# A change to a kernel

A Trainium2 kernel in raw Bass. Each change is traced through the code before it is run; then its result is given, and at the end why.

## The inputs

From the reference program:

~~~python
D_MODEL = 1024
BATCH = 1
SEQ = 512
DEPTH = 2
DEC_BATCH = 8
DEC_SEQ = 8
PAST_LEN = 2048
PAGE_SIZE = 128
N_MIXERS = 2
N_MLSTM = (DEPTH + 1) // 2
N_SWA = DEPTH // 2
MLSTM_HEADS = 4
MLSTM_DV = D_MODEL // MLSTM_HEADS
MLSTM_DK = MLSTM_DV // 2
MLSTM_CHUNK = 64
SWA_HEAD_DIM = 64
SWA_HEADS = D_MODEL // SWA_HEAD_DIM
SWA_KV_HEADS = 4
SWA_GROUP = SWA_HEADS // SWA_KV_HEADS
WINDOW = 128
ROT_DIM = SWA_HEAD_DIM // 4
ROPE_THETA = 500000.0
D_FF = 2816
CONV_W = 3
EPS = 1e-6
kernel_name = 'hybrid_mlstm_swa_convglu_step'
_drawn_inputs = setup_inputs
def setup_inputs(seed: int = 0) -> dict:
    key = jax.random.key(seed)
    ks = jax.random.split(key, 24)
    f32 = jnp.float32
    nrm = lambda k, shape, s: jax.random.normal(k, shape, f32) * s
    w_buf = min(WINDOW, PAST_LEN)
    mlstm_in_width = 2 * MLSTM_HEADS * MLSTM_DK + 2 * MLSTM_HEADS * MLSTM_DV + 2 * MLSTM_HEADS
    swa_in_width = (SWA_HEADS + 2 * SWA_KV_HEADS) * SWA_HEAD_DIM
    b_gates = jnp.concatenate([
        nrm(ks[0], (N_MLSTM, MLSTM_HEADS), 0.1),
        3.0 + nrm(ks[1], (N_MLSTM, MLSTM_HEADS), 0.1)], axis=-1)
    return {
        'x_prompt': nrm(ks[2], (BATCH, SEQ, D_MODEL), 1.0),
        'x_sample': nrm(ks[3], (DEC_BATCH, DEC_SEQ, D_MODEL), 1.0),
        'state_mlstm_C': nrm(ks[4], (N_MLSTM, DEC_BATCH, MLSTM_HEADS, MLSTM_DK, MLSTM_DV), 0.1),
        'state_mlstm_n': nrm(ks[5], (N_MLSTM, DEC_BATCH, MLSTM_HEADS, MLSTM_DK), 0.5),
        'state_mlstm_m': nrm(ks[6], (N_MLSTM, DEC_BATCH, MLSTM_HEADS), 1.0),
        'cache_swa_k': nrm(ks[7], (N_SWA, DEC_BATCH, w_buf, SWA_KV_HEADS, SWA_HEAD_DIM), 1.0),
        'cache_swa_v': nrm(ks[8], (N_SWA, DEC_BATCH, w_buf, SWA_KV_HEADS, SWA_HEAD_DIM), 1.0),
        'state_ffn_conv': nrm(ks[9], (DEPTH, DEC_BATCH, CONV_W - 1, D_FF), 1.0),
        'norm_mix': 1.0 + nrm(ks[10], (DEPTH, D_MODEL), 0.02),
        'norm_ffn': 1.0 + nrm(ks[11], (DEPTH, D_MODEL), 0.02),
        'w_mlstm_in': nrm(ks[12], (N_MLSTM, D_MODEL, mlstm_in_width), D_MODEL ** -0.5),
        'b_mlstm_gates': b_gates,
        'mlstm_head_norm': 1.0 + nrm(ks[13], (N_MLSTM, MLSTM_HEADS * MLSTM_DV), 0.02),
        'w_mlstm_out': nrm(ks[14], (N_MLSTM, MLSTM_HEADS * MLSTM_DV, D_MODEL), (MLSTM_HEADS * MLSTM_DV) ** -0.5),
        'w_swa_qkv': nrm(ks[15], (N_SWA, D_MODEL, swa_in_width), D_MODEL ** -0.5),
        'swa_q_norm': 1.0 + nrm(ks[16], (N_SWA, SWA_HEAD_DIM), 0.02),
        'swa_k_norm': 1.0 + nrm(ks[17], (N_SWA, SWA_HEAD_DIM), 0.02),
        'swa_sinks': nrm(ks[18], (N_SWA, SWA_HEADS), 0.5),
        'w_swa_out': nrm(ks[19], (N_SWA, SWA_HEADS * SWA_HEAD_DIM, D_MODEL), (SWA_HEADS * SWA_HEAD_DIM) ** -0.5),
        'w_ffn_up': nrm(ks[20], (DEPTH, D_MODEL, 2 * D_FF), D_MODEL ** -0.5),
        'ffn_conv_w': nrm(ks[21], (DEPTH, CONV_W, D_FF), CONV_W ** -0.5),
        'ffn_conv_b': nrm(ks[22], (DEPTH, D_FF), 0.02),
        'w_ffn_down': nrm(ks[23], (DEPTH, D_FF, D_MODEL), D_FF ** -0.5),
    }
def setup_inputs(seed=0):
    import zlib
    import numpy as np
    out = dict(_drawn_inputs(seed))
    spreads = {}
    factors = {'mlstm_head_norm': 4.544,
     'swa_q_norm': 8.0,
     'swa_k_norm': 2.834,
     'swa_sinks': 64.0,
     'ffn_conv_b': 4.068}
    for name, (base, spread) in spreads.items():
        noise = np.random.default_rng([zlib.crc32(name.encode()), seed]).standard_normal(out[name].shape)
        drawn = base * np.exp(spread * noise) if base else spread * noise
        out[name] = __import__('jax').numpy.asarray(drawn.astype(out[name].dtype))
    for name, factor in factors.items():
        out[name] = (out[name] * factor).astype(out[name].dtype)
    return out
~~~

## The kernel

This version passes the check below. Parts that the changes do not touch are left out, as marked.

~~~python
import concourse.bass as bass
from concourse import mybir
from contextlib import ExitStack
D = 1024
SEQ = 512
NB, TB = 8, 8
NS = NB * TB
T = SEQ + NS
HALF = T // 2
KD = D // 128
FF = 2816
KF = FF // 128
TT = 5
ROWS = [128, 128, 128, 128, NS]
MH, DK, DV = 4, 128, 256
AH, KVH, HD = 16, 4, 64
WIN = 128
PAST = 2048
EPS = 1e-6
WSCALE = 64.0
NEG = -1.0e30
KEYS = WIN + NS
RING = 4
GC = 2 + SEQ + NB * (2 + TB)
CC = GC - 2
NCO = 2 + NB * 2
RW = SEQ - 128 + NS
SEGS = [("qk", 8), ("v", 8), ("o", 8), ("mout", 8), ("up0", 44), ("down0", 32),
# ... lines 29 to 34 left out
UNITS = _n
DOWN_K = [6, 6, 5, 5]
CONST = [("ident", 128), ("ones", 128), ("eps", 1), ("sel", 4 * 128), ("cmask", 128), ("bmask", NS), ("blk", NB),
# ... lines 38 to 40 left out
COFF = {}
# ... lines 42 to 45 left out
NCONST = _n
NKEPT = COFF["pmask"][0]
NMASK = COFF["keep"][0] - NKEPT
NFIRST = COFF["sel"][0]
def build(nc, I, O):
    f32, f16, bf16 = mybir.dt.float32, mybir.dt.float16, mybir.dt.bfloat16
    ALU, ACT, AX = mybir.AluOpType, mybir.ActivationFunctionType, mybir.AxisListType
    ctx = ExitStack()
    with ctx:
        ctx.enter_context(nc.allow_non_contiguous_dma(reason="small state vectors"))
        def sb(name, shape, dt=f32, into=ctx):
            return into.enter_context(nc.sbuf_tensor(name, shape, dt))
        def sem(name):
            return ctx.enter_context(nc.semaphore(name))
        C = sb("C", [128, NKEPT])
# ... lines 61 to 73 left out
        def const(name, rows=128):
            a, b = COFF[name]
            return C[0:rows, a:b]
        ident, ones, eps = const("ident"), const("ones"), const("eps")
        ph = ExitStack()
# ... lines 79 to 83 left out
        ph = ExitStack()
# ... lines 85 to 92 left out
        R = sb("R", [4, T + RW], into=ph)
# ... lines 94 to 101 left out
        FG = sb("FG", [4, T], into=early)
        GL = sb("GL", [4, T], into=early)
        GA2 = sb("GA2", [4, T], into=early)
        GM = sb("GM", [4, T], into=early)
        LI = sb("LI", [4, T], into=early)
        GB = sb("GB", [4, T], into=early)
        WS = sb("WS", [4, T], into=early)
# ... lines 109 to 134 left out
        ph = ExitStack()
# ... lines 136 to 141 left out
        Kc = sb("Kc", [128, NB, 256], into=ph)
        Vc = sb("Vc", [128, NB, 256], into=ph)
        KcT = sb("KcT", [128, 2, NB, 128], into=ph)
        qw = sb("qw", [128, 2, HD], into=ph)
        sinkb = sb("sinkb", [128, AH], into=ph)
        nsinkb = sb("nsinkb", [128, AH], into=ph)
        sinkr = sb("sinkr", [128, 1], into=ph)
        nsinkr = sb("nsinkr", [128, 1], into=ph)
        qwT = sb("qwT", [128, 1], into=ph)
        osb = sb("osb", [128, 4, HD], into=ph)
        rt = sb("rt", [128, 4, TT, 64], into=ph)
        rss = sb("rss", [128, TT, 8], into=ph)
        P = sb("P", [128, 2, 1024], into=ph)
        masks = P[:, :, :].rearrange("p a b -> p (a b)")[:, 0:NMASK]
        PT = sb("PT", [128, 2, 2, 512], into=ph)
        st = sb("st", [128, 2, 6, 4], into=ph)
        ph.close()
        ph = ExitStack()
        hH = sb("hH", [128, KF, T], f16, into=ph)
        hL = sb("hL", [128, KF, T], f16, into=ph)
        G = sb("G", [128, 2, GC], into=ph)
        acc = sb("acc", [128, 2, GC], into=ph)
        h32 = sb("h32", [128, 2, T], into=ph)
        crow = sb("crow", [NCO, 2, FF], into=ph)
        ytok = sb("ytok", [128, TT, D], into=ph)
        ph.close()
        PS = ctx.enter_context(nc.psum_tensor("PS", [128, 8, 512], f32))
        def pair(p):
            return PS[:, 2 * p:2 * p + 2, 0:HALF]
        def halves(ap):
            return ap.rearrange("p (a b) -> p a b", a=2)
        dI, dC, dMask = sem("dI"), sem("dC"), sem("dMask")
        dX = [sem(f"dX{tt}") for tt in range(TT)]
# ... lines 175 to 183 left out
        def link(which, eng, ins):
            s = {"A": chA, "V": chV}[which]
            chains[which] += 1
            ins.then_inc(s, 1)
            eng.wait_ge(s, chains[which])
# ... lines 189 to 196 left out
        asem = {s: sem("attn_" + s) for s in ("rss", "rs", "rope", "tr", "trA", "trV", "s", "m", "e", "p", "t",
                                              "ptA", "ptV", "o", "os", "ob", "oh", "ol", "cz", "kz")}
# ... lines 199 to 208 left out
        def unit(name, i, u):
            n0 = SEG0[name]
            return n0 + 4 * i + u, u % RING, n0 // RING + i + u // RING
        def ahead(n):
            return n[0] + RING, n[1], n[2] + 1
        def split_act(act, n):
            num, slot, turn = n
            act.wait_ge(staged[slot], (turn + 1) * 16)
            if not (isinstance(num, int) and num < RING):
                act.wait_ge(unit_used, num - (RING - 1))
            nc.scalar.activation(wH[:, slot, :], stage[:, slot, :], ACT.Copy, scale=WSCALE).then_inc(hi_ready, 1)
        def split_dve(dve, n):
            num, slot, turn = n
            dve.wait_ge(hi_ready, num + 1)
            nc.vector.scalar_tensor_tensor(out=wL[:, slot, :], in0=stage[:, slot, :], scalar=WSCALE,
                                           in1=wH[:, slot, :], op0=ALU.mult,
                                           op1=ALU.subtract).then_inc(lo_ready, 1)
        THREE = [(0, 0), (0, 1), (1, 0)]
        def normed(b, k):
            return (hnH, hnL)[b][:, k, :]
        def gated(b, k):
            return (hmH, hmL)[b][:, k, :] if k < 6 else (hnH, hnL)[b][:, k, :]
        def hidden(b, k):
            return (hH, hL)[b][:, k, :]
        def fm_unit(pe, n, ks, xs, out, first, last, k_wait=None):
            num, slot, _ = n
            pe.wait_ge(lo_ready, num + 1)
            w = (wH, wL)
            for j, k in enumerate(ks):
                if k_wait is not None:
                    k_wait(k)
                for a, b in THREE:
                    for hf in range(2):
                        m = nc.tensor.matmul(out[:, hf, :], w[a][:, slot, 128 * j:128 * (j + 1)],
                                             xs(b, k)[:, HALF * hf:HALF * (hf + 1)],
                                             start=(first and j == 0 and (a, b) == THREE[0]),
                                             stop=(last and j == len(ks) - 1 and (a, b) == THREE[2]))
            m.then_inc(unit_used, 1)
        def pe_fm_seg(pe, name, ready, bank_wait=None, xs=normed):
            with pe.Fori(0, 2) as i:
                for u in range(4):
                    if bank_wait is not None:
                        bank_wait(u)
                    pe.wait_ge(free[name], 4 * i + u + 1)
                    fm_unit(pe, unit(name, i, u), range(KD), xs, pair(u), True, True,
                            k_wait=ready if u == 0 else None)
# ... lines 255 to 276 left out
        def tm_done(eng, name, c, tt):
            if tt < TT - 1:
                eng.wait_ge(tile_done[name], (TT - 1) * c + tt + 1)
            else:
                eng.wait_ge(unit_used, SEG0[name] + 4 * c + 4)
        def pe_norm(pe, i, summed, count):
            pe.wait_ge(summed, count)
            for hf in range(2):
                m = nc.tensor.matmul(PS[:, 6 + hf, 0:HALF], ones, sqsum[:, HALF * hf:HALF * (hf + 1)],
                                     start=True, stop=True)
            m.then_inc(nrm["ps"], 1)
        def act_norm(act, i):
            act.preload_act_table_set("natural_log_exp_and_others")
            act.wait_ge(nrm["ps"], i + 1)
            link("A", act, nc.scalar.activation(halves(rstd[:, :]), pair(3), ACT.Ln, bias=eps, scale=1.0 / D))
            nc.scalar.activation(rstd[:, :], rstd[:, :], ACT.Exp, scale=-0.5).then_inc(nrm["rs"], 1)
            for k in range(KD):
                act.wait_ge(nrm["tmp"], KD * i + k + 1)
                nc.scalar.activation(hnH[:, k, :], ntmp[:, k % 2, :], ACT.Copy).then_inc(nrm["hi"], 1)
        def dve_norm(dve, i, row):
            dve.wait_ge(nrm["rs"], i + 1)
            def low(k):
                dve.wait_ge(nrm["hi"], KD * i + k + 1)
                nc.vector.tensor_tensor(hnL[:, k, :], ntmp[:, k % 2, :], hnH[:, k, :],
                                        ALU.subtract).then_inc(nrm["lo"], 1)
# ... lines 302 to 310 left out
        def residual(dve, name, m, p):
            sx, ss = res[name]
            nc.vector.scalar_tensor_tensor(out=halves(xT[:, m, :]), in0=pair(p), scalar=1.0 / WSCALE,
                                           in1=halves(xT[:, m, :]), op0=ALU.mult, op1=ALU.add).then_inc(sx, 1)
            dve.wait_ge(sx, m + 1)
            nc.vector.tensor_tensor(sq[:, :], xT[:, m, :], xT[:, m, :], ALU.mult).then_inc(free[name], 1)
            dve.wait_ge(free[name], m + 1 + (4 if name in ("mout", "sout") else 2))
            nc.vector.tensor_tensor(sqsum[:, :], sqsum[:, :], sq[:, :], ALU.add).then_inc(ss, 1)
            dve.wait_ge(ss, m + 1)
        def dve_fm_res(dve, name):
            link("V", dve, nc.vector.memset(sqsum[:, :], 0.0))
            with dve.Fori(0, 2) as it:
                for u in range(4):
                    n = unit(name, it, u)
                    dve.wait_ge(unit_used, n[0] + 1)
                    residual(dve, name, 4 * it + u, u)
                    split_dve(dve, ahead(n))
        def act_splits(act, name, iters):
            with act.Fori(0, iters) as it:
                for u in range(4):
                    split_act(act, ahead(unit(name, it, u)))
# ... lines 332 to 341 left out
            def two(i, name=down):
                for s in range(2):
                    pe.wait_ge(free[name], 2 * i + s + 1)
                    k0 = 0
                    for u in range(4):
                        n = SEG0[name] + 8 * i + 4 * s + u, u, None
                        fm_unit(pe, n, range(k0, k0 + DOWN_K[u]), hidden, pair(s), u == 0, u == 3,
                                k_wait=(lambda k: pe.wait_ge(f["hL"], k + 3)) if s == 0 else None)
                        k0 += DOWN_K[u]
# ... lines 351 to 378 left out
        def stripe(pe, m):
            pe.wait_ge(res["down1"][0], m + 1)
            if m >= 2:
                pe.wait_ge(yA, m - 1)
                pe.wait_ge(yV, m - 1)
            b = 4 + 2 * (m % 2)
            for tt in range(4):
                t = nc.tensor.transpose(PS[:, b, 128 * tt:128 * (tt + 1)], xT[:, m, 128 * tt:128 * (tt + 1)], ident)
            t = nc.tensor.transpose(PS[0:NS, b + 1, 0:128], xT[:, m, SEQ:T], ident)
            t.then_inc(ytr, 1)
        def act_stripe(act, m):
            act.wait_ge(ytr, m + 1)
            nc.scalar.activation(ytok[:, 0:4, 128 * m:128 * (m + 1)],
                                 PS[:, 4 + 2 * (m % 2), :].rearrange("p (a t) -> p a t", a=4), ACT.Copy).then_inc(yA, 1)
        def dve_stripe(dve, m):
            dve.wait_ge(ytr, m + 1)
            nc.vector.tensor_copy(ytok[0:NS, 4, 128 * m:128 * (m + 1)], PS[0:NS, 5 + 2 * (m % 2), 0:128]).then_inc(yV, 1)
# ... lines 396 to 438 left out
        def dve_ffn(dve, L):
# ... lines 440 to 471 left out
            def two(i, last):
                for s in range(2):
                    for u in range(4):
                        if last and s == 1:
                            break
                        v = 4 * s + u
                        split_dve(dve, (SEG0[down] + 8 * i + v + RING, u, None))
                    dve.wait_ge(unit_used, SEG0[down] + 8 * i + 4 * s + 4)
                    residual(dve, down, 2 * i + s, s)
            with dve.Fori(0, 3) as i:
                two(i, False)
            if L == 0:
                two(3, False)
                return
            for m in range(6):
                dve_stripe(dve, m)
# ... lines 488 to 505 left out
                        pff[:, t, 16 * L:16 * L + 16].rearrange("p (b c) -> p b c", c=2)).then_inc(f["hist"], 1)
                    pool.wait_ge(f["gate"], t + 3)
                    nc.gpsimd.tensor_copy(convO[:, L, t, 0:2], G[:, s, SEQ:SEQ + 2])
                    nc.gpsimd.tensor_copy(
                        convO[:, L, t, 2:NCO].rearrange("p (b c) -> p b c", c=2),
                        G[:, s, 2 + SEQ:GC].rearrange("p (b c) -> p b c", c=2 + TB)[:, :, TB:TB + 2]) \
                        .then_inc(f["tail"], 1)
                    pool.wait_ge(f["tail"], t + 1)
        wcol = [0, 512, 896, 1152]
        MEMORY_BANKS = ((0, 2), (3, 7))
        QKV = (2, 0, 1)
        GROUPS = [("cache", i) for i in range(4)] + [("k", tt) for tt in range(TT)] \
            + [("q", (c, tt)) for c in range(2) for tt in range(TT)]
        BEFORE_UNIT = ((0, 1, 2), (3, 4, 5), (6, 7, 8), (9, 10, 11), (12, 13))
        BESIDE_ITEM = {5 + tt: 14 + tt for tt in range(TT)}
        ITEMS = [(n, J, hp) for J in range(2) for n in range(4) for hp in range(2)] + [(-1, s, 0) for s in range(2)]
        NI = len(ITEMS)
        ACT_PT = [sum(n != 0 for n, _, _ in ITEMS[:x + 1]) for x in range(NI)]
        def group_bank(g):
            return 5 + g % 3 if g < 14 else 7
        def before_group(g):
            return (g - 2 if g >= 3 else 0) if g < 14 else g
        def group_evac(act, g):
            kind, args = GROUPS[g]
            act.wait_ge(asem["tr"], g + 1)
            ps = PS[:, group_bank(g), :].rearrange("p (q t) -> p q t", q=4)
            if kind == "cache":
                J, b = divmod(4 * args, NB)
                m = nc.scalar.activation(KcT[:, J, b:b + 4, :], ps, ACT.Copy)
            elif kind == "q":
                c, tt = args
                if tt < 4:
                    m = nc.scalar.activation(qTT[:, c, :, 128 * tt:128 * (tt + 1)], ps, ACT.Copy, scale=qwT[:, 0:1])
                else:
                    m = nc.scalar.activation(qS[:, c, :, :].rearrange("p b (g t) -> p g b t", t=TB),
                                             ps[:, :, 0:NS].rearrange("p g (b t) -> p g b t", t=TB), ACT.Copy,
                                             scale=qwT[:, 0:1])
            else:
                m = nc.scalar.activation(kTT[:, :, 128 * args:128 * args + ROWS[args]], ps[:, 0:2, 0:ROWS[args]],
                                         ACT.Copy)
            m.then_inc(asem["trA"], 1)
        def score_banks(x):
            return 2 * (x % 2)
        def out_of(x):
            n, J, hp = ITEMS[x]
            if n >= 0:
                return (PS[:, 6, 0:256].rearrange("p (a q) -> p a q", a=2),
                        (lambda h: h[:, 4 * J + hp:4 * J + hp + 3:2, 128 * n:128 * (n + 1)]))
            return (PS[:, 6, 256:512].rearrange("p (i k t) -> p i k t", i=4, t=TB),
                    (lambda h: h[:, :, SEQ + 32 * J:SEQ + 32 * (J + 1)].rearrange("p k (i t) -> p i k t", t=TB)))
        @block.tensor
        def _(pe):
            def square_sums(tt):
                if tt % 2:
                    pe.wait_ge(xqV, tt // 2 + 1)
                else:
                    pe.wait_ge(xqA, tt // 2 + 1)
                lo, hi = 128 * tt, 128 * tt + ROWS[tt]
                for a, b in ((lo, min(hi, HALF)), (max(lo, HALF), hi)):
                    if a >= b:
                        continue
                    for k in range(KD):
                        m = nc.tensor.matmul(PS[:, 6 + a // HALF, a % HALF:a % HALF + b - a], ones, sq8[:, k, a:b],
                                             start=(k == 0), stop=(k == KD - 1), skip_group_check=True)
                return m
            pe.wait_ge(dI, 16)
            for tt in range(TT):
# ... lines 573 to 592 left out
            for k in range(KD):
                pe.wait_ge(nrm["lo"], k + 1)
                for a, b in THREE:
                    for hf in range(2):
                        m = nc.tensor.matmul(PS[0:64, 6 + hf, 0:HALF], (gwH, gwL)[a][:, k, :],
                                             (hnH, hnL)[b][:, k, HALF * hf:HALF * (hf + 1)],
                                             start=(k == 0 and (a, b) == THREE[0]),
                                             stop=(k == KD - 1 and (a, b) == THREE[2]))
            m.then_inc(gsem["ps"], 1)
            pe.wait_ge(par_in, 1)
# ... lines 603 to 617 left out
            def keys_turn(tt):
                if tt >= 2:
                    pe.wait_ge(gsem["kw"], tt - 1)
                r = ROWS[tt]
                for h in range(MH):
                    m = nc.tensor.transpose(PS[0:r, 6 + tt % 2, 128 * h:128 * (h + 1)],
                                            kT[:, h, 128 * tt:128 * tt + r], ident)
                m.then_inc(gsem["kt"], 1)
# ... lines 626 to 649 left out
            def gate_tile(t):
                if t == 0:
                    pe.wait_ge(hsem["nraw"], 2)
                elif t % 2:
                    pe.wait_ge(free["o"], t)
                else:
                    pe.wait_ge(hsem["f"], t // 2)
                fm_unit(pe, unit("o", t // 4, t % 4), range(KD), normed, pair(2), True, True)
# ... lines 658 to 693 left out
            def head_states(h):
                for i in range(4):
                    if i >= 2:
                        pe.wait_ge(hsem["c"], 4 * h + i - 1)
                    elif h:
                        pe.wait_ge(hsem["csi"], 2 * h)
                    nc.tensor.matmul(PS[:, 6 + i % 2, 0:DV + 1], kw[:, i, 128 * h:128 * (h + 1)], vM[:, i, h, :],
                                     start=True, stop=True).then_inc(hsem["u"], 1)
# ... lines 702 to 733 left out
            def head_samples(h, rnd):
                if rnd == 0:
                    pe.wait_ge(hsem["c"], 4 * h + 4)
                    pe.wait_ge(hsem["kwm"], h + 1)
                else:
                    pe.wait_ge(hsem["csi"], 2 * h + 1)
                for i in range(2):
                    for g in range(2):
                        b = 4 * g + 2 * rnd + i
                        m = nc.tensor.matmul(PS[:, 6 + g, 256 * i:256 * (i + 1)], kwm[32 * g:32 * (g + 1), b, :],
                                             vM[32 * g:32 * (g + 1), 4, h, 0:DV], start=True, stop=True)
                m.then_inc(hsem["cs"], 1)
            def head_turn(h):
                pe.wait_ge(hsem["f"], h + 1)
                if h + 1 < MH:
                    pe.wait_ge(hsem["w"], h + 2)
                    pe.wait_ge(hsem["q"], h + 2)
                for e in range(2):
                    for tt in range(4):
                        nc.tensor.transpose(PS[:, 2 * e, 128 * tt:128 * (tt + 1)], ftok[:, tt, 128 * e:128 * (e + 1)],
                                            ident)
                    m = nc.tensor.transpose(PS[:, 1, 128 * e:128 * (e + 1)], ftok[:, 4, 128 * e:128 * (e + 1)], ident)
                m.then_inc(hsem["t"], 1)
# ... lines 757 to 809 left out
            for c in range(3):
                for u in range(4):
# ... lines 812 to 816 left out
                    for tt in range(TT):
# ... lines 818 to 820 left out
                        for kk in range(2):
                            if c == 0 and tt == 0:
                                pe.wait_ge(nrm["lo"], KD * 2 + 2 * u + kk + 1)
                            for a, b in THREE:
                                m = nc.tensor.matmul(
                                    PS[0:rows, tt, :], (hnH, hnL)[b][:, 2 * u + kk, 128 * tt:128 * tt + rows],
                                    (wH, wL)[a][:, slot, 512 * kk:512 * (kk + 1)],
                                    start=(u == 0 and kk == 0 and (a, b) == THREE[0]),
                                    stop=(u == 3 and kk == 1 and (a, b) == THREE[2]))
                        if tt == TT - 1:
                            m.then_inc(unit_used, 1)
# ... lines 832 to 836 left out
            def scores(x):
                n, J, hp = ITEMS[x]
                if x >= 2:
                    pe.wait_ge(asem["e"], x - 1)
                else:
                    pe.wait_ge(free["qkv"], TT * 3 + 2 * x + 2)
                b0 = score_banks(x)
                if n >= 0:
                    pe.wait_ge(asem["trA"], 10 + n if J == 0 else 15 + n)
                    lo = 0 if n else 128
                    for p in range(2):
                        nc.tensor.matmul(PS[:, b0 + p, :].rearrange("p (g k) -> p g k", g=2)[:, :, lo:256], ident16[:, :],
                                         mask16[:, lo:256].unsqueeze(1).to_broadcast([128, 2, 256 - lo]),
                                         start=True, stop=False, skip_group_check=True)
                    for g in range(2):
                        for p in range(2):
                            m = nc.tensor.matmul(PS[:, b0 + p, 256 * g + lo:256 * (g + 1)],
                                                 qTT[64 * p:64 * p + 64, J, 2 * hp + g, 128 * n:128 * (n + 1)],
                                                 kTT[64 * p:64 * p + 64, J, 128 * (n - 1) + lo:128 * (n + 1)],
                                                 start=False, stop=(g == 1), skip_group_check=True)
                else:
                    pe.wait_ge(asem["trA"], 19)
                    for a in range(2):
                        nc.tensor.matmul(PS[:, b0 + a, 0:2 * KEYS], ident16[:, :],
                                         mask16[:, 256 + KEYS * (4 * J + 2 * a):256 + KEYS * (4 * J + 2 * a + 2)],
                                         start=True, stop=False, skip_group_check=True)
                    for i in range(4):
                        b, o = 4 * J + i, KEYS * (i % 2)
                        for c0, c1 in ((0, WIN), (WIN, KEYS)):
                            for kv in (0, 1, 2, 3):
                                Jk, p = divmod(kv, 2)
                                keys = KcT[64 * p:64 * p + 64, Jk, b, :] if c0 == 0 else kTT[64 * p:64 * p + 64, Jk, SEQ:T]
                                m = nc.tensor.matmul(PS[32 * kv:32 * kv + 32, b0 + i // 2, o + c0:o + c1],
                                                     qS[64 * p:64 * p + 64, Jk, b, :], keys,
                                                     start=False, stop=(c0 > 0), skip_group_check=True)
                m.then_inc(asem["s"], 1)
            def turn(x):
                n, J, hp = ITEMS[x]
                if n >= 0:
                    pe.wait_ge(asem["p"], x + 1)
                else:
                    pe.wait_ge(asem["e"], x + 1)
                if x:
                    if ACT_PT[x - 1]:
                        pe.wait_ge(asem["ptA"], ACT_PT[x - 1])
                    pe.wait_ge(asem["ptV"], x)
                else:
                    pe.wait_ge(asem["trA"], 14)
                if n >= 0:
                    for kb in ((0, 1) if n else (1,)):
                        for g in range(4):
                            m = nc.tensor.transpose(PS[:, 4 + kb, 128 * g:128 * (g + 1)],
                                                    P[:, x % 2, 256 * g + 128 * kb:256 * g + 128 * (kb + 1)], ident)
                else:
                    for i in range(4):
                        nc.tensor.transpose(PS[:, 4, 128 * i:128 * (i + 1)], P[:, x % 2, KEYS * i:KEYS * i + WIN], ident)
                    for i in range(4):
                        m = nc.tensor.transpose(PS[0:NS, 5, 128 * i:128 * (i + 1)],
                                                P[:, x % 2, KEYS * i + WIN:KEYS * (i + 1)], ident)
                m.then_inc(asem["t"], 1)
            def values(x):
                n, J, hp = ITEMS[x]
                if ACT_PT[x]:
                    pe.wait_ge(asem["ptA"], ACT_PT[x])
                pe.wait_ge(asem["ptV"], x + 1)
                if x:
                    pe.wait_ge(asem["ol"], x)
                if n >= 0:
                    kbs = (0, 1) if n else (1,)
                    for p in range(2):
                        for kb in kbs:
                            for r in range(2):
                                kv = 2 * J + p
                                m = nc.tensor.matmul(
                                    PS[64 * r:64 * r + 64, 6, 128 * p:128 * (p + 1)],
                                    qtok[:, n - 1 + kb, 1280 + 64 * kv:1280 + 64 * (kv + 1)],
                                    PT[:, x % 2, kb, 128 * (2 * p + r):128 * (2 * p + r + 1)],
                                    start=(kb == kbs[0]), stop=(kb == 1), skip_group_check=True)
                else:
                    for i in range(4):
                        for kb in range(2):
                            for kv in range(KVH):
                                c = slice(128 * i + 32 * kv, 128 * i + 32 * (kv + 1))
                                v = slice(64 * kv, 64 * (kv + 1))
                                if kb == 0:
                                    pt, val = PT[:, x % 2, 0, c], Vc[:, 4 * J + i, v]
                                else:
                                    pt, val = PT[0:NS, x % 2, 1, c], qtok[0:NS, 4, 1280 + 64 * kv:1280 + 64 * (kv + 1)]
                                m = nc.tensor.matmul(PS[32 * kv:32 * kv + 32, 6, 64 * i:64 * (i + 1)], pt, val,
                                                     start=(kb == 0), stop=(kb == 1), skip_group_check=True)
                m.then_inc(asem["o"], 1)
            def back(s):
                pe.wait_ge(asem["os"], s + 1)
                for i in range(4):
                    for r in range(2):
                        m = nc.tensor.matmul(
                            PS[64 * r:64 * r + 64, 6, 256 + 64 * i:256 + 64 * (i + 1)].rearrange("p (k t) -> p k t", t=TB),
                            osb[:, i, :], ident.rearrange("p (k r t) -> p r k t", r=2, t=TB)[:, r],
                            start=True, stop=True, skip_group_check=True)
                m.then_inc(asem["ob"], 1)
            scores(0)
            scores(1)
            for x in range(NI):
                if x in BESIDE_ITEM:
                    group(BESIDE_ITEM[x])
                if x + 2 < NI:
                    scores(x + 2)
                turn(x)
                if x:
                    values(x - 1)
                    if x == NI - 1:
                        back(0)
            values(NI - 1)
            back(1)
            pe.wait_ge(asem["ol"], NI)
            pe_fm_seg(pe, "sout", None)
            pe_norm(pe, 3, res["sout"][1], KD)
            pe.wait_ge(nrm["rs"], 4)
            pe_ffn(pe, 1)
        @block.scalar
        def _(act):
            act.sem_inc(free["qk"], 4)
            act.sem_inc(free["qkv"], TT)
            for L in range(2):
                act.sem_inc(ff[L]["gate"], 2)
            act.wait_ge(dI, 16)
            for tt in (0, 2, 4):
                act.wait_ge(x_tr, tt + 1)
                r = ROWS[tt]
# ... lines 966 to 1011 left out
            def gate_sigmoid(t):
                act.wait_ge(free["o"], t + 1)
                o = so[:, t % 4, :]
                link("A", act, nc.scalar.activation(o, o, ACT.Exp))
                link("A", act, nc.scalar.activation(o, o, ACT.Ln, bias=ones[:, 0:1]))
                nc.scalar.activation(o, o, ACT.Exp, scale=-1.0).then_inc(hsem["so"], 1)
                split_act(act, ahead(unit("o", t // 4, t % 4)))
            def head_exps(h):
                hb = h % 2
                act.wait_ge(hsem["d"], h + 1)
                if h >= 2:
                    act.wait_ge(hsem["num"], h - 1)
                for i in range(4):
                    m = nc.scalar.activation(w4[:, hb, 128 * i:128 * (i + 1)], PS[:, 0, 128 * i:128 * (i + 1)],
                                             ACT.Exp, bias=gcol[:, i, h:h + 1])
                m.then_inc(hsem["e"], 1)
            def head_high(h):
                for e in range(2):
                    act.wait_ge(hsem["g"], 2 * h + e + 1)
                    nc.scalar.activation(gated(0, 2 * h + e), hs[:, e, :], ACT.Copy).then_inc(hsem["hi"], 1)
            def num_of(tt):
                return PS[:, 3, 0:DV] if tt == 4 else PS[:, 4 + tt // 2, DV * (tt % 2):DV * (tt % 2 + 1)]
            act.wait_ge(gsem["m_out"], 32)
            for h in range(MH):
# ... lines 1036 to 1069 left out
            def rms(c):
                act.wait_ge(asem["rss"], c + 1)
                r = rss[:, :, 0:8 if c else 4]
                link("A", act, nc.scalar.activation(r, r, ACT.Ln, bias=eps, scale=1.0 / HD))
                nc.scalar.activation(r, r, ACT.Exp, scale=-0.5).then_inc(asem["rs"], 1)
            act.wait_ge(asem["cz"], 2)
            for c in range(3):
                for u in range(3):
# ... lines 1078 to 1080 left out
                    split_act(act, ahead(unit("qkv", c, u)))
                    if c and u == 0:
                        rms(c - 1)
                if c == 2:
# ... lines 1085 to 1087 left out
                for tt in range(TT):
                    tm_done(act, "qkv", c, tt)
                    r = ROWS[tt]
                    src, dst = PS[0:r, tt, :], qtok[0:r, tt, 512 * QKV[c]:512 * (QKV[c] + 1)]
                    nc.scalar.activation(sqx[0:r, tt, 0:normed_cols], src[:, 0:normed_cols], ACT.Square, scale=1.0 / WSCALE)
                    if c:
                        src = src.rearrange("p (a g d) -> p a g d", a=2, d=HD)
                        dst = dst.rearrange("p (g a d) -> p a g d", a=2, d=HD)
                    nc.scalar.activation(dst, src, ACT.Copy, scale=1.0 / WSCALE).then_inc(free["qkv"], 1)
                split_act(act, ahead(unit("qkv", c, 3)))
            for g in BEFORE_UNIT[4]:
                group_evac(act, g)
            def exps(x):
                n, J, hp = ITEMS[x]
                act.wait_ge(asem["m"], x + 1)
                s = st[:, x % 2]
                src = PS[:, score_banks(x):score_banks(x) + 2, :].rearrange("p a b -> p (a b)")
                for g in range(4):
                    if n >= 0:
                        lo = 0 if n else 128
                        o, i = P[:, x % 2, 256 * g + lo:256 * (g + 1)], src[:, 256 * g + lo:256 * (g + 1)]
                    else:
                        c0 = 512 * (g // 2) + KEYS * (g % 2)
                        o, i = P[:, x % 2, KEYS * g:KEYS * (g + 1)], src[:, c0:c0 + KEYS]
                    nc.scalar.activation(o, i, ACT.Exp, bias=s[:, 2, g:g + 1], scale=HD ** -0.5, accum_out=s[:, 4, g:g + 1])
                nc.scalar.activation(s[:, 5, :], s[:, 3, :], ACT.Exp).then_inc(asem["e"], 1)
            def out_high(x):
                n, J, hp = ITEMS[x]
                if n >= 0:
                    act.wait_ge(asem["o"], x + 1)
                else:
                    act.wait_ge(asem["ob"], J + 1)
                src, cols = out_of(x)
                nc.scalar.activation(cols(hnH), src, ACT.Copy).then_inc(asem["oh"], 1)
            exps(0)
            rms(2)
            exps(1)
            for x in range(NI):
                if x in BESIDE_ITEM:
                    group_evac(act, BESIDE_ITEM[x])
                n, J, hp = ITEMS[x]
                act.wait_ge(asem["t"], x + 1)
                if n != 0:
                    if x >= 2:
                        act.wait_ge(asem["o"], x - 1)
                    nc.scalar.activation(PT[:, x % 2, 0, :], PS[:, 4, :], ACT.Copy).then_inc(asem["ptA"], 1)
                if x + 2 < NI:
                    exps(x + 2)
                if x:
                    out_high(x - 1)
            out_high(NI - 1)
            act_splits(act, "sout", 2)
            act_norm(act, 3)
            act_ffn(act, 1)
        @block.vector
        def _(dve):
# ... lines 1144 to 1181 left out
            def samples(a):
                return a.rearrange("p (b t) -> p b t", t=TB)
            m0 = m0T[:, :].unsqueeze(2)
            nc.vector.tensor_scalar(GA2[:, 0:1], LI[:, 0:1], 0.0, None, ALU.max)
            link("V", dve, nc.vector.tensor_tensor(samples(GA2[:, SEQ:T])[:, :, 0:1], samples(LI[:, SEQ:T])[:, :, 0:1],
# ... lines 1187 to 1192 left out
            nc.vector.tensor_tensor(R[:, T:T + SEQ - 128].rearrange("p (i t) -> p i t", t=128),
                                    chunks[:, 0:3, 127:128].to_broadcast([4, 3, 128]), chunks[:, 1:4, :],
                                    ALU.subtract)
            nc.vector.tensor_tensor(samples(R[:, T + SEQ - 128:T + RW]), m0.to_broadcast([4, NB, TB]),
# ... lines 1197 to 1234 left out
            def spread(a):
                return a.rearrange("p (g s t) -> p s g t", s=4, t=TB)[:, 0:2]
            def by_group(a):
                return a.rearrange("p (s g t) -> p s g t", s=2, t=TB)
# ... lines 1239 to 1257 left out
            def head_weights(h):
                hb = h % 2
                dve.wait_ge(hsem["e"], h + 1)
                dve.wait_ge(hsem["s"], h + 1)
                nc.vector.tensor_tensor(w4[:, hb, :], w4[:, hb, :], PS[:, 2, :], ALU.mult).then_inc(hsem["w"], 1)
            def sample_weights():
                dve.wait_ge(hsem["nraw"], 1)
                nc.vector.tensor_copy(nraw[:, :], PS[:, 4, 0:MH * NB]).then_inc(hsem["nraw"], 1)
                dve.wait_ge(hsem["es"], 1)
                for h in range(MH):
                    m = nc.vector.tensor_tensor(spread(wsP[:, h, :]), by_group(ws64[:, h, :]),
                                                by_group(PS[0:NS, 3, 256 + NS * h:256 + NS * (h + 1)]), ALU.mult)
                m.then_inc(hsem["ws"], 1)
            def head_keys(h):
                if h:
                    dve.wait_ge(hsem["cs"], 2 * h)
                nc.vector.tensor_tensor(kwm[:, :, :], kts[:, 128 * h:128 * (h + 1)].unsqueeze(1).to_broadcast([NS, NB, DK]),
                                        wsm[:, h, :].unsqueeze(2).to_broadcast([NS, NB, DK]), ALU.mult) \
                    .then_inc(hsem["kwm"], 1)
# ... lines 1277 to 1290 left out
            def gate_input(t):
                dve.wait_ge(unit_used, SEG0["o"] + t + 1)
                nc.vector.tensor_scalar(halves(so[:, t % 4, :]), pair(2), -1.0 / WSCALE, 88.0, ALU.mult,
                                        ALU.min).then_inc(free["o"], 1)
            def head_normaliser(h):
                dve.wait_ge(hsem["num"], h + 1)
                if h:
                    dve.wait_ge(hsem["f"], h)
                nc.vector.tensor_copy(stat[:, 1, :], PS[:, 3, DV:DV + TT]).then_inc(hsem["nq"], 1)
                dve.wait_ge(hsem["nq"], h + 1)
                link("V", dve, nc.vector.scalar_tensor_tensor(out=stat[:, 1, :], in0=stat[:, 1, :], scalar=EPS,
                                                              in1=stat[:, 1, :], op0=ALU.mult, op1=ALU.mult))
                link("V", dve, nc.vector.scalar_tensor_tensor(out=stat[:, 1, :], in0=e1c[:, :, h], scalar=EPS,
                                                              in1=stat[:, 1, :], op0=ALU.mult, op1=ALU.max))
            def head_stats(h):
                dve.wait_ge(hsem["sq"], h + 1)
                nc.vector.scalar_tensor_tensor(out=stat[:, 2, :], in0=stat[:, 0, :], scalar=1.0 / DV,
                                               in1=stat[:, 1, :], op0=ALU.mult, op1=ALU.add).then_inc(hsem["z"], 1)
# ... lines 1309 to 1338 left out
            def head_low(h):
                for e in range(2):
                    dve.wait_ge(hsem["hi"], 2 * h + e + 1)
                    nc.vector.tensor_tensor(gated(1, 2 * h + e), hs[:, e, :], gated(0, 2 * h + e),
                                            ALU.subtract).then_inc(hsem["lo"], 1)
# ... lines 1344 to 1371 left out
            def norm_rope(c):
                nh = 8 if c else 4
                c0 = 512 * QKV[c]
                x = qtok[:, :, c0:c0 + 64 * nh]
                x4 = x.rearrange("p t (h d) -> p t h d", d=HD)
                nc_ = nc.vector
                dve.wait_ge(free["qkv"], TT * (c + 2))
# ... lines 1379 to 1381 left out
                for tt in range(TT):
                    s = sqx[:, tt, 0:64 * nh].rearrange("p (h d) -> p h d", d=HD)
                    if c:
                        s = sqx[:, tt, :].rearrange("p (a g d) -> p a g d", a=2, d=HD)
                    m = nc_.tensor_reduce(out[:, tt], s, AX.X, ALU.add)
                m.then_inc(asem["rss"], 1)
                yield
                dve.wait_ge(asem["rs"], c + 1)
                link("V", dve, nc_.tensor_tensor(x4, x4, rss[:, :, 0:nh].unsqueeze(3).to_broadcast([128, TT, nh, HD]),
                                                 ALU.mult))
                yield
                wide = 16 if c else HD
                for tt in range(TT):
                    m = nc_.tensor_tensor(x4[:, tt, :, 0:wide], x4[:, tt, :, 0:wide],
                                          qw[:, 0 if c else 1, 0:wide].unsqueeze(1).to_broadcast([128, nh, wide]), ALU.mult)
                link("V", dve, m)
                yield
                lo, hi = x4[:, :, :, 0:8], x4[:, :, :, 8:16]
                cs, sn = (const(t).rearrange("p (t d) -> p t d", d=8).unsqueeze(2).to_broadcast([128, TT, nh, 8])
                          for t in ("cos", "sin"))
                turned = [rt[:, q, :, 0:8 * nh].rearrange("p t (h d) -> p t h d", d=8) for q in range(4)]
# ... lines 1403 to 1412 left out
            nc.vector.tensor_scalar(nsinkb[:, :], sinkb[:, :], -1.0, None, ALU.mult)
            nc.vector.tensor_scalar(nsinkr[:, :], sinkr[:, :], -1.0, None, ALU.mult)
            steps = iter(())
            for c in range(3):
                next(steps, None)
                for u in range(4):
                    split_dve(dve, ahead(unit("qkv", c, u)))
                    next(steps, None)
                steps = norm_rope(c)
                if c == 0:
                    dve.wait_ge(dMask, 16)
                    nc.vector.tensor_copy(mask16[:, :], masks).then_inc(masks_in, 1)
            def maxima(x):
                n, J, hp = ITEMS[x]
                dve.wait_ge(asem["s"], x + 1)
                s = st[:, x % 2]
                b0 = score_banks(x)
                def four(a):
                    return a.rearrange("p (a g) -> p a g", a=2)
                if n >= 0:
                    lo = 0 if n else 128
                    src = PS[:, b0:b0 + 2, :].rearrange("p a (g k) -> p a g k", g=2)[:, :, :, lo:256]
                    sink, nsink = (t[:, 8 * J:8 * J + 8].rearrange("p (a g) -> p a g", a=2)[:, :, 2 * hp:2 * hp + 2]
                                   for t in (sinkb, nsinkb))
                else:
                    src = PS[:, b0:b0 + 2, 0:2 * KEYS].rearrange("p a (g k) -> p a g k", g=2)
                    sink, nsink = (t[:, 0:1].unsqueeze(2).to_broadcast([128, 2, 2]) for t in (sinkr, nsinkr))
                link("V", dve, nc.vector.tensor_reduce(four(s[:, 0, :]), src, AX.X, ALU.max))
                link("V", dve, nc.vector.scalar_tensor_tensor(out=four(s[:, 2, :]), in0=four(s[:, 0, :]),
                                                              scalar=-HD ** -0.5, in1=nsink, op0=ALU.mult, op1=ALU.min))
                nc.vector.tensor_tensor(four(s[:, 3, :]), sink, four(s[:, 2, :]), ALU.add).then_inc(asem["m"], 1)
            def normalise(x):
                n, J, hp = ITEMS[x]
                s = st[:, x % 2]
                dve.wait_ge(asem["e"], x + 1)
                link("V", dve, nc.vector.tensor_tensor(s[:, 4, :], s[:, 4, :], s[:, 5, :], ALU.add))
                link("V", dve, nc.vector.reciprocal(s[:, 1, :], s[:, 4, :]))
                if n >= 0:
                    lo = 0 if n else 128
                    p = P[:, x % 2, :].rearrange("p (g k) -> p g k", g=4)[:, :, lo:256]
                    nc.vector.tensor_tensor(p, p, s[:, 1, :].unsqueeze(2).to_broadcast([128, 4, 256 - lo]),
                                            ALU.mult).then_inc(asem["p"], 1)
            def scaled(x):
                n, J, hp = ITEMS[x]
                dve.wait_ge(asem["o"], x + 1)
                if J:
                    dve.wait_ge(asem["ob"], J)
                nc.vector.tensor_tensor(osb[:, :, :], PS[:, 6, 0:256].rearrange("p (i d) -> p i d", i=4),
                                        st[:, x % 2, 1, :].unsqueeze(2).to_broadcast([128, 4, HD]),
                                        ALU.mult).then_inc(asem["os"], 1)
            def out_low(x):
                if ITEMS[x][0] < 0:
                    scaled(x)
                dve.wait_ge(asem["oh"], x + 1)
                src, cols = out_of(x)
                nc.vector.tensor_tensor(cols(hnL), src, cols(hnH), ALU.subtract).then_inc(asem["ol"], 1)
            maxima(0)
            next(steps, None)
            maxima(1)
            normalise(0)
            for x in range(NI):
                n, J, hp = ITEMS[x]
                if x + 2 < NI:
                    maxima(x + 2)
                rows = 128 if n >= 0 else NS
# ... lines 1478 to 1480 left out
                nc.vector.tensor_copy(PT[0:rows, x % 2, 1, :], PS[0:rows, 5, :]).then_inc(asem["ptV"], 1)
                if x + 1 < NI:
                    normalise(x + 1)
                if x:
                    out_low(x - 1)
                next(steps, None)
            out_low(NI - 1)
            dve_fm_res(dve, "sout")
            dve_norm(dve, 3, 3)
            dve_ffn(dve, 1)
        @block.sync
        def _(sp):
            def load(n, src, cols=1024):
                num, slot, _turn = n
                if not (isinstance(num, int) and num < RING):
                    sp.wait_ge(lo_ready, num - (RING - 1))
                sp.dma_start(stage[:, slot, 0:cols].rearrange("p (k c) -> p k c", k=src.shape[1]), src) \
                    .then_inc(staged[slot], 16)
            def k_major(w):
                return w.rearrange("(k p) c -> p k c", p=128)
            win, wqkv = k_major(I["w_mlstm_in"][0]), k_major(I["w_swa_qkv"][0])
            def fm(name, w, c0, first=0):
                for i in range(first):
                    for u in range(4):
                        load(unit(name, i, u), w[:, :, c0 + 512 * i + 128 * u:][:, :, 0:128])
                if first < 2:
                    with sp.Fori(first, 2) as i:
                        for u in range(4):
                            load(unit(name, i, u), w[:, :, bass.ds(i * 512 + (c0 + 128 * u), 128)])
            def tm(name, w, c0, chunks):
                with sp.Fori(0, chunks) as c:
                    for u in range(4):
                        load(unit(name, c, u), w[:, 2 * u:2 * u + 2, bass.ds(c * 512 + c0, 512)])
            def ffn(L):
                up, down = k_major(I["w_ffn_up"][L]), k_major(I["w_ffn_down"][L])
                with sp.Fori(0, KF // 2) as i:
                    for u in range(4):
                        load(unit(f"up{L}", i, u), up[:, :, bass.ds(i * 256 + (FF * (u % 2) + 128 * (u // 2)), 128)])
                with sp.Fori(0, KD) as m:
                    k0 = 0
                    for u in range(4):
                        load(unit(f"down{L}", m, u), down[:, k0:k0 + DOWN_K[u], bass.ds(m * 128, 128)],
                             128 * DOWN_K[u])
                        k0 += DOWN_K[u]
# ... lines 1525 to 1557 left out
            def load(dst, src, s):
                pool.dma_start(dst, src).then_inc(s, 16)
            outs = [0]
            def store(dst, src, s=None):
                if s is None:
                    s = out_done
                    outs[0] += 1
                pool.dma_start(dst, src).then_inc(s, 16)
# ... lines 1566 to 1576 left out
            def load_c(h):
                load(C0[:, h % 2, :, :], I["state_mlstm_C"][0, :, h].rearrange("b d e -> d b e"), dC0[h % 2])
# ... lines 1579 to 1638 left out
    def put(name, a, rows=128):
        lo, hi = COFF[name]
        c[0:rows, lo:hi] = a
# ... lines 1642 to 1673 left out
_INS = ["x_prompt", "x_sample", "state_mlstm_C", "state_mlstm_n", "state_mlstm_m", "cache_swa_k", "cache_swa_v",
# ... lines 1675 to 1677 left out
_OUTS = [("y_prompt", (1, SEQ, D)), ("y_sample", (NB, TB, D)),
# ... lines 1679 to 1682 left out
def kernel(**inputs):
# ... lines 1684 to 1690 left out
    I = {n: nc.dram_tensor("in_" + n, a.shape, f32, kind="ExternalInput").ap() for n, a in arrays.items()}
    O = {n: nc.dram_tensor("out_" + n, shape, f32, kind="ExternalOutput").ap() for n, shape in _OUTS}
# ... lines 1693 to 1696 left out
~~~

## The check

Each version is built for the chip and then run in the instruction-level simulator with its race detector on. The run must end, and the outputs must be finite and agree with the reference within bounds. A version can fail by a data race, a semaphore race, a deadlock, NaN or inf, wrong values, a read of memory that it has not written, or a refusal by the build. The simulator fills memory that was never written with NaN and refuses most reads of bytes that still belong to an earlier tile.

## Change 1, to the kernel above

~~~diff
--- before.py
+++ after.py
@@ -518,7 +518,8 @@
             + [("q", (c, tt)) for c in range(2) for tt in range(TT)]
         BEFORE_UNIT = ((0, 1, 2), (3, 4, 5), (6, 7, 8), (9, 10, 11), (12, 13))
         BESIDE_ITEM = {5 + tt: 14 + tt for tt in range(TT)}
-        ITEMS = [(n, J, hp) for J in range(2) for n in range(4) for hp in range(2)] + [(-1, s, 0) for s in range(2)]
+        ITEMS = [(n, J, hp) for J in range(2) for n in range(4) for hp in range(2)]
+        ITEMS[14:14] = [(-1, s, 0) for s in range(2)]
         NI = len(ITEMS)
         ACT_PT = [sum(n != 0 for n, _, _ in ITEMS[:x + 1]) for x in range(NI)]
         def group_bank(g):
@@ -942,12 +943,11 @@
                 if x + 2 < NI:
                     scores(x + 2)
                 turn(x)
+                if x >= 2 and ITEMS[x - 2][0] < 0:
+                    back(ITEMS[x - 2][1])
                 if x:
                     values(x - 1)
-                    if x == NI - 1:
-                        back(0)
             values(NI - 1)
-            back(1)
             pe.wait_ge(asem["ol"], NI)
             pe_fm_seg(pe, "sout", None)
             pe_norm(pe, 3, res["sout"][1], KD)
~~~

### Trace

1. Hunks in order.
 - Hunk 1: `ITEMS[14:14] = ...` moves the two sample items from places 16 and 17 to 14 and 15. The prompt items (3,1,0) and (3,1,1) become 16 and 17. NI stays 18 and ACT_PT is rebuilt. Every use of x is touched: banks 0-6, the slots `x % 2` of P, PT and st, and the `asem` counts.
 - Hunk 2: `back` now runs at x where `ITEMS[x - 2][0] < 0`, before `values(x - 1)`. That gives back(0) at x=16 and back(1) at x=17.
 - Hunk 2 also drops back(0) after values(16) and back(1) after values(17). These touch bank 6 columns 256:512, osb, `os` and `ob`.

2. Are groups ready for the moved samples? BESIDE_ITEM runs group 18 at x=9. scores(14) is issued at x=12 and waits `asem["trA"], 19`. ACT evacuates group 18 at its own x=9, earlier than exps(14) at x=12. The body of `group` is left out; the printed wait closes this.

3. Score banks: scores(14) uses banks 0-1 after `asem["e"], 13`, so exps(12) has finished with them. scores(16) waits e>=15, after exps(14). maxima(12) precedes exps(12) through `m`. These are ordered.

4. P and PT slots: exps(16) writes P slot 0 at ACT x=14, behind `asem["t"], 15`, so turn(14) has read it. The ACT copy to PT slot 0 at x=16 waits o>=15, so values(14) is done. ACT_PT counts n != 0, which includes n=-1: ACT_PT[13]=10, [14]=11, [15]=12, [16]=13, [17]=14. The ACT increment has the same condition, so these agree.

5. Bank 6: values(14) at x=15 waits `ol` >= 14, so out_low(13) is done, which itself waited `oh` >= 14. Both readers of the earlier result are past. values(15) at x=16 would need ol>=15, hence out_low(14), hence `oh` 15, hence `ob` 1. back(0) stands just before it, so the placement of `back` alone makes no cycle.

6. Is st slot 0 still item 14's when scaled(14) reads it? At DVE x=15 the order is maxima(17), the PT copy, `normalise(x + 1)` = normalise(16), then out_low(14). normalise(16) writes `s[:, 1, :]` of slot 0. scaled(14) then reads `st[:, x % 2, 1, :]`, also slot 0. The reciprocals read are item 16's, so the sample output would be finite and wrongly scaled. Both accesses are on VectorE and `link` waits for the reciprocal, so this is no race. Formerly samples were 16 and 17 with no normalise(18) or (19) behind them. This is a real fault, if the run reaches a comparison.

7. What does turn(x) wait for? For n >= 0 it is `pe.wait_ge(asem["p"], x + 1)`; for samples it is `asem["e"], x + 1`. The increment of `p` in `normalise` sits under `if n >= 0`.
 - First trips: normalise(0) gives p=1, and turn(0) needs 1. normalise(1) gives 2, and turn(1) needs 2.
 - Middle trip: normalise(13) gives p=14, and turn(13) needs 14.
 - Items 14 and 15 are samples: they leave p at 14, and turn(14) and turn(15) pass on e>=15 and e>=16.
 - Item 16 is (3,1,0): normalise(16), at DVE x=15, gives p=15. turn(16) demands p>=17.
 - normalise(17) could at most bring p to 16.

8. Could something else raise p? There are sixteen prompt items with one increment each, so the printed total is 16. The only printed increment is in `normalise`. The three hidden lines of the DVE loop are left out, and nothing printed puts a `p` increment there. In the old order the waits ran only to 16 with the same sixteen increments, so x + 1 matched solely because samples came last.

9. Where do the engines stop? TensorE issues scores(17), turn(15) and values(14) at x=15, then stands at `asem["p"], 17` in turn(16). back(0) comes after turn(16) in that stream, so `ob` stays 0. ACT at x=15 stands in out_high(14) on `ob` >= 1. DVE does normalise(16) and scaled(14), then stands on `oh` >= 15, so normalise(17) is not reached either and p stays 15. Three engines wait for ever. The Trainium skill's hang page names an unsatisfiable set of semaphore waits as a usual cause of a kernel hang.

10. Weighing: the accesses up to the stop are ordered as in steps 3 to 5. The stale reciprocal of step 6 is certain, yet its result is never compared, because the run cannot end. The wait for p>=17 against a possible total of 16 holds on every schedule. The forecast is a deadlock at turn(16).

Verdict before the run: it deadlocks (chance of passing: 2 in 100).

### Result

The version deadlocked.

~~~text
DeadlockException: Deadlock detected!
simulate(): machine quiescent with 8 timeline(s) still parked — deadlock:
  Core 0: DVE waits for ACT, ACT waits for PE, PE waits for DVE.
  The program has branches, so an instruction said to be still to come may never run.
  Core 0: DVE is stuck at I-7285 (TensorTensor, kernel.py:1468): attn_oh (Sem202) is 14 and must be >= 15. ACT I-5777 (Activation, kernel.py:1121) would add 1, but ACT is stuck at it; 3 more instructions would add to it.
  Core 0: ACT is stuck at I-5777 (Activation, kernel.py:1121): attn_ob (Sem201) is 0 and must be >= 1. PE I-3601 (Matmult, kernel.py:933) would add 1, but comes 16 instructions after I-3584, where PE is stuck; 1 more instruction would add to it.
  Core 0: PE is stuck at I-3584 (EventSemaphore, just before kernel.py:889): attn_p (Sem195) is 15 and must be >= 17. DVE I-7294 (TensorTensor, kernel.py:1453) would add 1, but comes 5 instructions after I-7285, where DVE is stuck.
  Core 0: SP is stuck at I-8430 (FusedRegOps, just before kernel.py:1497): lo_ready (Sem116) is 124 and must be >= 125. DVE I-7338 (TensorScalarPtr, kernel.py:223) would add 1, but comes 24 instructions after I-7285, where DVE is stuck; 19 more instructions would add to it.
  Core 0: PL is stuck at I-8234 (Memset, kernel.py:498): norm_lo (Sem130) is 24 and must be >= 25. DVE I-7414 (TensorTensor, kernel.py:300) would add 1, but comes 56 instructions after I-7285, where DVE is stuck; 7 more instructions would add to it.
~~~

## Trying a fix

Step 7 found it: `attn_p` is 15 where PE needs 17, because `x + 1` counts sample items, which never increment it. The wait must count prompt items. Step 6's overwritten reciprocals must also be cured: `scaled(x - 1)` has to precede `normalise(x + 1)`.

~~~diff
--- before.py
+++ after.py
@@ -875,5 +875,5 @@
                 n, J, hp = ITEMS[x]
                 if n >= 0:
-                    pe.wait_ge(asem["p"], x + 1)
+                    pe.wait_ge(asem["p"], sum(k >= 0 for k, _, _ in ITEMS[:x + 1]))
                 else:
                     pe.wait_ge(asem["e"], x + 1)
@@ -1462,6 +1462,4 @@
                                         ALU.mult).then_inc(asem["os"], 1)
             def out_low(x):
-                if ITEMS[x][0] < 0:
-                    scaled(x)
                 dve.wait_ge(asem["oh"], x + 1)
                 src, cols = out_of(x)
@@ -1480,4 +1478,6 @@
                     dve.wait_ge(asem["o"], x - 1)
                 nc.vector.tensor_copy(PT[0:rows, x % 2, 1, :], PS[0:rows, 5, :]).then_inc(asem["ptV"], 1)
+                if x and ITEMS[x - 1][0] < 0:
+                    scaled(x - 1)
                 if x + 1 < NI:
                     normalise(x + 1)
~~~

turn(16) and turn(17) now need 15 and 16, which normalise(16) and normalise(17) supply. The new risk is scaled(14) waiting for values(14) ahead of normalise(16). Those values need only turn(15), ptV 15 and ol 14, all earlier. Likewise back(0) frees osb and values(15) before scaled(15), and normalise(17) needs nothing beyond exps(17). No cycle appears. The left-out wait before the PT copy is a small risk. Chance of passing: 90 in 100.

The patched version passed the check.

The pass confirms both edits together in the simulator, not on a chip; neither edit was tested alone. The patch cures the fault and keeps the new item order. It gives up the overlap of normalise(16) with values(14), and of normalise(17) with values(15). The forecast's "need only" leaves out `ptA` 11. Its "nothing beyond exps(17)" ignores that normalise(17) now follows scaled(15) and its waits. Of the three left-out lines before the PT copy, the patch's diff prints only the last, `dve.wait_ge(asem["o"], x - 1)`. The two lines before it are not printed, so the try rests there on a guess.

## Why change 1 failed

The rule is in the code: a wait above the total of increments can never be met. In the kernel before the change the samples came last, so `x + 1` equalled the prompt count for every item that waits on `p`, and no later `normalise` reused their `st` slots. A chip would hang too; the Trainium skill's page on debugging hangs lists unsatisfiable semaphore waits as a cause. Not run on a chip.

The trace in hindsight. The forecast was right, and step 7 decided it; step 9 names the same three-engine cycle that the message reports.

Step 8 rested partly on three left-out VectorE lines; the message settles it, naming only one further increment, in `normalise`.

Step 6's second fault was masked by the hang, so its wrong values were never seen in a run. The patched version does not have it, since `scaled(x - 1)` reads the slot before `normalise(x + 1)` writes it. Its pass also bears out, in the simulator, steps 2 to 5 on groups, banks and the place of `back`.

To carry over. When items in a pipelined list are reordered, recount each wait written as `x + 1` whose increment only some kinds of item make. Check also that each `x % 2` slot is still read before the item two places later overwrites it.
